# A change to a kernel

A Trainium2 kernel in raw Bass. Each change is traced through the code before it is run; then its result is given, and at the end why.

## The inputs

From the reference program:

~~~python
D_MODEL = 1024
BATCH = 1
SEQ = 256
DEPTH = 2
CHUNK = 64
Q_BLOCK = 128
D_FF = 2816
C_CONV = 512
CONV_WIDTH = 31
N_HEADS = 8
NOPE_DIM = 64
ROPE_DIM = 32
QK_DIM = NOPE_DIM + ROPE_DIM
V_DIM = 64
Q_LORA = 256
KV_LORA = 256
ROPE_THETA = 10000.0
EPS = 1e-6
D_IN = 2 * C_CONV + Q_LORA + KV_LORA + ROPE_DIM + 2 * D_MODEL
kernel_name = 'hybrid_conformer_mla_gated'
_drawn_inputs = setup_inputs
def setup_inputs(seed: int = 0) -> dict:
    key = jax.random.key(seed)
    ks = jax.random.split(key, 32)
    def nrm(k, shape, fan_in):
        return jax.random.normal(k, shape, jnp.float32) * fan_in ** -0.5
    def gain(k, shape):
        return 1.0 + 0.05 * jax.random.normal(k, shape, jnp.float32)
    def small(k, shape, s):
        return s * jax.random.normal(k, shape, jnp.float32)
    x = jax.random.normal(ks[0], (BATCH, SEQ, D_MODEL), jnp.float32)
    offset = jax.random.randint(ks[1], (BATCH, 1), 0, 1024, dtype=jnp.int32)
    positions = offset + jnp.arange(SEQ, dtype=jnp.int32)[None, :]
    return {
        'x': x,
        'positions': positions,
        'ffn1_norm': gain(ks[2], (DEPTH, D_MODEL)),
        'ffn1_w_gate': nrm(ks[3], (DEPTH, D_MODEL, D_FF), D_MODEL),
        'ffn1_w_up': nrm(ks[4], (DEPTH, D_MODEL, D_FF), D_MODEL),
        'ffn1_w_down': nrm(ks[5], (DEPTH, D_FF, D_MODEL), D_FF),
        'mix_norm': gain(ks[6], (DEPTH, D_MODEL)),
        'w_in': nrm(ks[7], (DEPTH, D_MODEL, D_IN), D_MODEL),
        'gate_bias': small(ks[8], (DEPTH, 2, D_MODEL), 0.1),
        'conv_w': nrm(ks[9], (DEPTH, CONV_WIDTH, C_CONV), CONV_WIDTH),
        'conv_b': small(ks[10], (DEPTH, C_CONV), 0.02),
        'conv_ln_g': gain(ks[11], (DEPTH, C_CONV)),
        'conv_ln_b': small(ks[12], (DEPTH, C_CONV), 0.02),
        'w_conv_out': nrm(ks[13], (DEPTH, C_CONV, D_MODEL), C_CONV),
        'cq_norm': gain(ks[14], (DEPTH, Q_LORA)),
        'ckv_norm': gain(ks[15], (DEPTH, KV_LORA)),
        'w_uq': nrm(ks[16], (DEPTH, Q_LORA, N_HEADS * QK_DIM), Q_LORA),
        'w_ukv': nrm(ks[17], (DEPTH, KV_LORA, N_HEADS * (NOPE_DIM + V_DIM)), KV_LORA),
        'q_norm': gain(ks[18], (DEPTH, QK_DIM)),
        'k_norm': gain(ks[19], (DEPTH, QK_DIM)),
        'w_mla_out': nrm(ks[20], (DEPTH, N_HEADS * V_DIM, D_MODEL), N_HEADS * V_DIM),
        'w_out': nrm(ks[21], (DEPTH, D_MODEL, D_MODEL), D_MODEL),
        'ffn2_norm': gain(ks[22], (DEPTH, D_MODEL)),
        'ffn2_w_gate': nrm(ks[23], (DEPTH, D_MODEL, D_FF), D_MODEL),
        'ffn2_w_up': nrm(ks[24], (DEPTH, D_MODEL, D_FF), D_MODEL),
        'ffn2_w_down': nrm(ks[25], (DEPTH, D_FF, D_MODEL), D_FF),
    }
def setup_inputs(seed=0):
    import zlib
    import numpy as np
    out = dict(_drawn_inputs(seed))
    spreads = {}
    factors = {'gate_bias': 3.198,
     'conv_b': 2.993,
     'conv_ln_b': 6.404,
     'cq_norm': 8.0,
     'ckv_norm': 7.192,
     'q_norm': 8.0,
     'k_norm': 8.0}
    for name, (base, spread) in spreads.items():
        noise = np.random.default_rng([zlib.crc32(name.encode()), seed]).standard_normal(out[name].shape)
        drawn = base * np.exp(spread * noise) if base else spread * noise
        out[name] = __import__('jax').numpy.asarray(drawn.astype(out[name].dtype))
    for name, factor in factors.items():
        out[name] = (out[name] * factor).astype(out[name].dtype)
    return out
~~~

## The kernel

This version passes the check below. Parts that the changes do not touch are left out, as marked.

~~~python
from contextlib import ExitStack
import numpy as np
import concourse.bass as bass
from concourse import mybir
ALU = mybir.AluOpType
ACT = mybir.ActivationFunctionType
AX = mybir.AxisListType
F32 = mybir.dt.float32
F32R = mybir.dt.float32r
BF16 = mybir.dt.bfloat16
I32 = mybir.dt.int32
P = 128
DEPTH = 2
D = 1024
SEQ = 256
TT = SEQ // P
KD = D // P
F = 2816
FC = 256
NCH = F // FC
C = 512
CT = C // P
W = 31
H = 8
NOPE, ROPE, VD = 64, 32, 64
QK = NOPE + ROPE
# ... lines 27 to 35 left out
UNIT = 4 * PR
RAW = 3
RING = 6
LEAD = 5
U_FFN = 3 * NCH
U_MIX = 24
U_LAYER = 2 * U_FFN + U_MIX
UB = (0, U_FFN + U_MIX)
UM = U_FFN
# ... lines 45 to 56 left out
V_LG = V_CB + CT
V_LB = V_LG + CT
V_CQ = V_LB + CT
V_CKV = V_CQ + 2
V_QK = V_CKV + 2
V_N = V_QK + 2
def unit_gu(f, c, h):
    if isinstance(c, int) and c == 0:
        return UB[f] + h
    return (c - 1) * 3 + (UB[f] + 2 + h)
def unit_down(f, c):
    if isinstance(c, int) and c == NCH - 1:
        return UB[f] + U_FFN - 1
    return c * 3 + (UB[f] + 4)
# ... lines 71 to 76 left out
def trunk(nc, a):
    with ExitStack() as ctx:
        def sb(name, shape, dt=F32):
            return ctx.enter_context(nc.sbuf_tensor(name, shape, dt))
        def sem(name):
            return ctx.enter_context(nc.semaphore(name))
        raw = sb("raw", [P, RAW, UNIT])
        whi = sb("whi", [P, RING, UNIT], F32R)
        wlo = sb("wlo", [P, RING, UNIT], F32R)
        x = sb("x", [P, TT, D])
        hThi = sb("hThi", [P, KD, SEQ], F32R)
        hTlo = sb("hTlo", [P, KD, SEQ], F32R)
        gThi = sb("gThi", [P, 4, SEQ], F32R)
        gTlo = sb("gTlo", [P, 4, SEQ], F32R)
        htok = sb("htok", [P, TT * D])
        gain = sb("gain", [P, D])
# ... lines 93 to 96 left out
        cacc = sb("cacc", [P, CT, SEQ])
        qkT = sb("qkT", [P, 2, 2 * SEQ])
        pT = sb("pT", [P, 2, 3 * P])
        bias = sb("bias", [P, C])
        mask = sb("mask", [P, SEQ])
        ident = sb("ident", [P, P])
# ... lines 103 to 108 stand in the diff
        small = sb("small", [P, 96 + TT * ROPE])
        expo = sb("expo", [P, 1])
        zero = sb("zero", [P, C], BF16)
        ss = small[:, 0:2]
        ms = small[:, 2:4]
        rs = small[:, 4:6]
# ... lines 115 to 123 left out
        sgate = gates[:, 0, 0:TT * FC].rearrange("p (t f) -> p t f", t=TT)
        gu = gates[:, 1, 0:TT * FC].rearrange("p (t f) -> p t f", t=TT)
        pr = gates[:, :, 2 * D - PR:2 * D]
        junk = gates[:, :, 0:H * QK]
        qtok = htok[:, 0:TT * H * QK].rearrange("p (t h d) -> p t h d", t=TT, h=H)
        otok = gain[:, :].rearrange("p (t n) -> p t n", t=TT)
        diag = qkT[:, 0, 0:SEQ].rearrange("p (t n) -> p t n", t=TT)
        tail = htok[:, TT * H * QK:TT * D]
# ... lines 132 to 137 stand in the diff
        wlo_ready = sem("wlo_ready")
        unit_free = sem("unit_free")
# ... lines 140 to 145 stand in the diff
        const_ready = sem("const_ready")
        dve_const = sem("dve_const")
        rope_step = sem("rope_step")
        trig_ready = sem("trig_ready")
        x_new = sem("x_new")
        sq_ready = sem("sq_ready")
        ms_ready = sem("ms_ready")
        rs_ready = sem("rs_ready")
        h_ready = sem("h_ready")
        ntr = sem("ntr")
        nhi = sem("nhi")
        nlo = sem("nlo")
        gu_done = sem("gu_done")
        silu_ready = sem("silu_ready")
        gu_ready = sem("gu_ready")
        gtr = sem("gtr")
        ghi = sem("ghi")
        glo = sem("glo")
# ... lines 164 to 223 left out
        stored = sem("stored")
        wg = (a["ffn1_w_gate"], a["ffn2_w_gate"])
        wu = (a["ffn1_w_up"], a["ffn2_w_up"])
        wd = (a["ffn1_w_down"], a["ffn2_w_down"])
        norms = (a["ffn1_norm"], a["mix_norm"], a["ffn2_norm"])
        def unit_waits(eng, l, u):
            eng.wait_ge(wlo_ready, l * U_LAYER + u + (RAW + 1))
        def unit_released(eng, l, u):
            eng.wait_ge(unit_free, l * U_LAYER + u + (RING + 1))
        def per_ffn(l, f, c, t):
            return l * (4 * NCH) + c * TT + (2 * NCH * f + t + 1)
        def per_norm(l, n, t):
            return l * (3 * TT) + (n * TT + t + 1)
        def per_norm_half(l, n, t, h):
            return l * (6 * TT) + ((n * TT + t) * 2 + h + 1)
        def slot(u, n):
            return u % n
        def view(t, u0, n, k):
            return t[:, slot(u0, RING), 0:n].rearrange("p (k n) -> p k n", k=k)
        def q_pieces(t):
            if t == 0:
# ... lines 245 to 255 stand in the diff
            def place(l, u, u0, pairs):
                sp.wait_ge(wlo_ready, l * U_LAYER + u + 1)
                for dst, src in pairs:
                    sp.dma_start(dst, src).then_inc(raw_landed[slot(u0, RAW)], 16)
            def gate_up(l, f, c, c0, h):
                u0 = unit_gu(f, c0, h)
                dst = raw[:, slot(u0, RAW), 0:2048].rearrange("p (k g n) -> p k g n", k=4, g=2)
                rows = slice(4 * h * P, 4 * (h + 1) * P)
                cols = bass.ds(c * FC, FC)
                place(l, unit_gu(f, c, h), u0, [
                    (dst[:, :, g, :], w[l, rows, cols].rearrange("(k p) n -> p k n", p=P))
                    for g, w in enumerate((wg[f], wu[f]))])
            def down(l, f, c, c0):
                u0 = unit_down(f, c0)
# ... lines 270 to 284 stand in the diff
                    down(l, f, c - 1, c0 - 1)
                def last():
                    for c in (NCH - 2, NCH - 1):
                        pair(c, c)
                    down(l, f, NCH - 1, NCH - 1)
                chunks(sp, f, first, pair, last)
            def block_of(l, u, w, r0, k, c0, n):
                dst = raw[:, slot(u, RAW), 0:k * n].rearrange("p (k n) -> p k n", k=k)
                src = w[l, r0:r0 + k * P, c0:c0 + n].rearrange("(k p) n -> p k n", p=P)
                h = k // 2
                place(l, u, u, [(dst[:, h:k], src[:, h:k]), (dst[:, 0:h], src[:, 0:h])])
# ... lines 296 to 302 stand in the diff
                    sp.dma_start(qkg[:, n, :], w[bass.ds(l, 1), NOPE:QK].to_broadcast([P, ROPE])).then_inc(vec_landed, 16)
                for h in range(2):
                    block_of(l, UM + M_PR + h, a["w_in"], 4 * h * P, 4, O1, PR)
# ... lines 306 to 315 left out
                for h in range(2):
                    block_of(l, UM + M_MLA + h, a["w_mla_out"], 2 * h * P, 2, 0, D)
                for h in range(2):
                    block_of(l, UM + M_CO + h, a["w_conv_out"], 2 * h * P, 2, 0, D)
# ... lines 320 to 330 stand in the diff
            nc.gpsimd.memset(expo[:, :], -0.5).then_inc(const_ready, 1)
            nc.gpsimd.memset(mean_of[:, :], 1.0 / C).then_inc(const_ready, 1)
            pool.wait_ge(const_ready, 3)
            nc.gpsimd.affine_select(out=ident[:, :], in_=ident[:, :], compare_op=ALU.not_equal, fill=1.0,
# ... lines 335 to 337 left out
            def norm(l, n):
                for t in range(TT):
                    pool.wait_ge(ms_ready, per_norm(l, n, t))
                    root(rs[:, t:t + 1], ms[:, t:t + 1]).then_inc(rs_ready, 1)
            for l in range(DEPTH):
# ... lines 343 to 423 left out
                unit_waits(pool, l, POOL_FIRST - 1)
                for u in range(POOL_FIRST, POOL_LAST + 1):
                    n = USED[u]
                    pool.wait_ge(whi_ready, l * U_LAYER + u + 1)
                    nc.gpsimd.tensor_tensor(wlo[:, slot(u, RING), 0:n], raw[:, slot(u, RAW), 0:n],
                                            whi[:, slot(u, RING), 0:n].bitcast(F32),
                                            ALU.subtract).then_inc(wlo_ready, 1)
                pool.wait_ge(lnv_ready, l + 1)
                root(rs, ms).then_inc(lnr_ready, 1)
                norm(l, 2)
        @block.tensor
        def _(pe):
            def products(out, lhs, rhs, start, stop, skip=False):
                (lh, ll), (rh, rl) = lhs, rhs
                nc.tensor.matmul(out, lh, rh, start=start, stop=False, skip_group_check=skip)
                nc.tensor.matmul(out, lh, rl, start=False, stop=False, skip_group_check=skip)
                return nc.tensor.matmul(out, ll, rh, start=False, stop=stop, skip_group_check=skip)
            def keep_busy(n):
                for _ in range(n):
                    nc.tensor.matmul(bank[:, 4, :], zero[:, 0:P], zero[:, :], start=True, stop=True)
            def hT(k, t=None):
                s = slice(0, SEQ) if t is None else slice(t * P, (t + 1) * P)
                return hThi[:, k, s], hTlo[:, k, s]
            def gT(k, t):
                return gThi[:, k, t * P:(t + 1) * P], gTlo[:, k, t * P:(t + 1) * P]
# ... lines 449 to 477 stand in the diff
                        if t == 1:
# ... lines 479 to 484 stand in the diff
                        pe.wait_ge(nlo, per_norm_half(l, n, 1, 1))
                    else:
                        pe.wait_ge(glo, per_ffn(l, f, c - 1, t))
                    for k in range(2):
                        ins = nc.tensor.transpose(bank[:, 6 + t, k * P:(k + 1) * P], gu[:, t, k * P:(k + 1) * P],
                                                  ident[:, :])
                    ins.then_inc(gtr, 1)
                def down(c, c0, t, last=False):
# ... lines 493 to 517 stand in the diff
                    gate_up(c, c0, 1)
                    down(c - 1, c0 - 1, 0)
# ... lines 520 to 526 stand in the diff
                    gate_up(c, c, 1)
                    turn(c, 0)
                    down(c - 1, c - 1, 0)
# ... lines 530 to 537 stand in the diff
                    for k in range(2):
                        for t in range(TT):
                            o = (k * TT + t) * P
                            ins = nc.tensor.transpose(bank[:, 6 + j, o:o + P],
                                                      pr[:, t, (2 * j + k) * P:(2 * j + k + 1) * P], ident[:, :])
                    ins.then_inc(lat_tr, 1)
            def conv_in(l, j, base, b0, between=None):
                for g in range(2):
                    u = UM + base + g
                    unit_waits(pe, l, u)
# ... lines 548 to 554 left out
                    ins.then_inc(unit_free, 1)
# ... lines 556 to 576 left out
            def head_probs(l, h):
# ... lines 578 to 582 left out
                nc.tensor.transpose(bank[:, 6, 2 * P:3 * P], prob[:, 1, P:2 * P], ident[:, :]).then_inc(pt_done, 1)
# ... lines 584 to 617 left out
            def mixer(l):
# ... lines 619 to 730 left out
                rows_out(l, UM + M_WO, 4, hT, 0, 4, acc_done, between={3: lambda: y_turn(1)})
                pe.wait_ge(yt_lo, l * 4 + 4)
                rows_out(l, UM + M_WO, 4, hT, 1, 2, acc_done, between={3: lambda: norm(l, 2, 0)})
# ... lines 734 to 740 stand in the diff
                ffn(l, 1)
        @block.scalar
        def _(act):
            def split(l, u0, turns=0):
                n = (l * (U_LAYER // RAW) + turns + (u0 // RAW + 1)) * 32
                act.wait_ge(raw_landed[slot(u0, RAW)], n)
                act.wait_ge(unit_free, l * U_LAYER + turns * RAW + (u0 + 1))
                nc.scalar.activation(whi[:, slot(u0, RING), 0:USED[u0]], raw[:, slot(u0, RAW), 0:USED[u0]],
# ... lines 749 to 758 stand in the diff
                    nc.scalar.activation(hThi[:, 4 * h:4 * h + 4, t * P:(t + 1) * P],
                                         bank[:, 6 + h, :].rearrange("p (k n) -> p k n", k=4),
                                         ACT.Copy).then_inc(nhi, 1)
            def ffn(l, f):
                def silu(c, t):
                    if t == 0:
# ... lines 765 to 771 stand in the diff
                        unit_released(act, l, c * 3 + (UB[f] - 2))
                    nc.scalar.activation(gThi[:, (c0 % 2) * 2:(c0 % 2) * 2 + 2, t * P:(t + 1) * P],
                                         bank[:, 6 + t, 0:2 * P].rearrange("p (k n) -> p k n", k=2),
                                         ACT.Copy).then_inc(ghi, 1)
                def first():
# ... lines 777 to 782 left out
                def pair(c, c0, i=0):
                    u = UB[f] + 2 + 3 * c0
                    split(l, u, i)
                    silu(c, 0)
                    round_gu(c - 1, c0 - 1, 1)
                    split(l, u + 1, i)
                    silu(c, 1)
                    round_gu(c, c0, 0)
                    split(l, u + 2, i)
# ... lines 792 to 810 left out
            def mixer(l):
# ... lines 812 to 814 left out
                def load_bias(g):
                    act.dma_start(bias[:, :], a["gate_bias"][l, g // 2:g // 2 + 1, (g % 2) * C:(g % 2 + 1) * C]
                                  .to_broadcast([P, C])).then_inc(bias_landed, 16)
# ... lines 818 to 836 left out
                for j in range(2):
                    act.wait_ge(lat_tr, l * 2 + j + 1)
                    for k in range(2):
                        nc.scalar.activation(gThi[:, 2 * j + k, :], bank[:, 6 + j, k * SEQ:(k + 1) * SEQ], ACT.Copy,
                                             scale=vec[:, V_CQ + 2 * j + k:V_CQ + 2 * j + k + 1]).then_inc(lat_hi, 1)
                one()
                unit_released(act, l, UM + M_C01 + 1)
                nc.scalar.activation(cacc[:, 0:2, :].rearrange("p c n -> p (c n)"), bank[:, 5, :], ACT.Tanh,
                                     scale=0.5).then_inc(tanh_ready, 1)
# ... lines 846 to 883 left out
                nc.scalar.activation(cacc[:, 2:4, :].rearrange("p c n -> p (c n)"), bank[:, 1, :], ACT.Tanh,
                                     scale=0.5).then_inc(tanh_ready, 1)
                one()
                one()
                def head_copy(h):
                    act.wait_ge(qkt_done, l * H + h + 1)
                    for j in range(2):
                        nc.scalar.activation(qkT[0:QK, h % 2, j * SEQ:(j + 1) * SEQ],
                                             bank[0:QK, 4, j * SEQ:(j + 1) * SEQ], ACT.Copy,
                                             scale=vec[0:QK, V_QK + j:V_QK + j + 1]).then_inc(qkt_ready, 1)
# ... lines 894 to 899 left out
                def head_probs(h):
                    act.wait_ge(pt_done, l * H + h + 1)
                    nc.scalar.activation(pT[:, h % 2, :], bank[:, 6, 0:3 * P], ACT.Copy).then_inc(pt_ready, 1)
                def gate_tanh(g):
                    for t in range(TT):
                        act.wait_ge(gate_sum, l * 8 + (g * 2 + t + 1))
                        o = gates[:, t, g * C:(g + 1) * C]
                        nc.scalar.activation(o, o, ACT.Tanh, scale=0.5).then_inc(gate_ready, 1)
# ... lines 908 to 925 left out
                nc.scalar.activation(csq, cacc[:, :, :], ACT.Square).then_inc(csq_ready, 1)
                for t in range(TT):
                    act.wait_ge(ot_done, l * 2 + t + 1)
                    nc.scalar.activation(hThi[:, 0:4, t * P:(t + 1) * P],
                                         bank[:, 4 + t, :].rearrange("p (k n) -> p k n", k=4),
# ... lines 931 to 937 stand in the diff
                    nc.scalar.activation(cacc[:, ct, :], cacc[:, ct, :], ACT.Silu,
                                         scale=vec[:, V_LG + ct:V_LG + ct + 1],
                                         bias=vec[:, V_LB + ct:V_LB + ct + 1]).then_inc(act_silu, 1)
                act.wait_ge(act_silu, (l + 1) * CT)
                nc.scalar.activation(gThi[:, :, :], cacc[:, :, :], ACT.Copy).then_inc(c_hi, 1)
                one()
                one()
                for t in range(TT):
                    for h in range(2):
                        act.wait_ge(yt_done, l * 4 + t * 2 + h + 1)
                        nc.scalar.activation(hThi[:, 4 * h:4 * h + 4, t * P:(t + 1) * P],
                                             bank[:, 2 * t + h, :].rearrange("p (k n) -> p k n", k=4),
                                             ACT.Copy).then_inc(yt_hi, 1)
                    if t == 0:
# ... lines 952 to 976 stand in the diff
                dve.wait_ge(whi_ready, l * U_LAYER + turns * RAW + (u0 + 1))
                n = USED[u0]
                nc.vector.tensor_tensor(wlo[:, slot(u0, RING), 0:n], raw[:, slot(u0, RAW), 0:n],
                                        whi[:, slot(u0, RING), 0:n].bitcast(F32),
                                        ALU.subtract).then_inc(wlo_ready, 1)
            def rest(out, in_, hi):
                return nc.vector.tensor_tensor(out, in_, hi.bitcast(F32), ALU.subtract)
            def norm_scale(l, n, t):
                dve.wait_ge(sq_ready, per_norm(l, n, t))
                nc.vector.tensor_scalar(ms[:, t:t + 1], ss[:, t:t + 1], 1.0 / D, EPS, ALU.mult,
                                        ALU.add).then_inc(ms_ready, 1)
# ... lines 988 to 994 stand in the diff
            def norm_rest(l, n, t):
                for h in range(2):
                    dve.wait_ge(nhi, per_norm_half(l, n, t, h))
# ... lines 998 to 1003 stand in the diff
                else:
                    unit_released(dve, l, u_last)
                nc.vector.scalar_tensor_tensor(out=x[:, t, :], in0=bank[:, b0:b0 + 2, :].rearrange("p b n -> p (b n)"),
                                               scalar=0.5, in1=x[:, t, :], op0=ALU.mult,
                                               op1=ALU.add).then_inc(x_new, 1)
            def ffn(l, f):
                def mul(c, t):
# ... lines 1011 to 1018 stand in the diff
                    rest(gTlo[:, (c0 % 2) * 2:(c0 % 2) * 2 + 2, t * P:(t + 1) * P],
                         bank[:, 6 + t, 0:2 * P].rearrange("p (k n) -> p k n", k=2), o).then_inc(glo, 1)
                def pair(c, c0, i=0):
                    u = UB[f] + 2 + 3 * c0
                    split(l, u, i)
                    mul(c, 0)
                    rest_gu(c - 1, c0 - 1, 1)
                    split(l, u + 1, i)
                    mul(c, 1)
                    rest_gu(c, c0, 0)
                    split(l, u + 2, i)
                split(l, UB[f] + 2)
                mul(0, 0)
                split(l, UB[f] + 3)
                mul(0, 1)
                rest_gu(0, 0, 0)
                split(l, UB[f] + 4)
                with dve.Fori(0, (NCH - 3) // 2) as i:
                    pair(i * 2 + 1, 1, i * 2)
                    pair(i * 2 + 2, 2, i * 2)
                pair(NCH - 2, NCH - 2)
                c = NCH - 1
                if f == 0:
                    split(l, UB[f] + 2 + 3 * c)
                else:
                    split(l, UB[f] + U_FFN - 1)
                mul(c, 0)
                rest_gu(c - 1, c - 1, 1)
                if f == 0:
                    split(l, UB[f] + 3 + 3 * c)
                mul(c, 1)
                rest_gu(c, c, 0)
                if f == 0:
                    split(l, UB[f] + 4 + 3 * c)
                rest_gu(c, c, 1)
            def mixer(l):
# ... lines 1055 to 1140 left out
                def head_max(h):
# ... lines 1142 to 1147 left out
                    nc.vector.tensor_tensor_reduce(out=prob[:, 0, 0:P], in0=bank[:, 5, 0:P], in1=mask[:, P:2 * P],
                                                   scale=neg_qscale[:, h:h + 1], scalar=3e38, op0=ALU.add,
                                                   op1=ALU.min, accum_out=neg_max[:, 0:1]).then_inc(max_ready, 1)
                    nc.vector.tensor_tensor_reduce(out=prob[:, 1, :], in0=bank[:, 5, P:3 * P], in1=mask[:, :],
                                                   scale=neg_qscale[:, H + h:H + h + 1], scalar=3e38, op0=ALU.add,
# ... lines 1153 to 1205 left out
                for t in range(TT):
                    nc.vector.tensor_scalar(diag[:, t, :], ident[:, :], rs[:, t:t + 1], float(C), ALU.mult,
                                            ALU.mult).then_inc(diag_ready, 1)
                dve.wait_ge(lnb_done, l + 1)
                nc.vector.tensor_tensor(cacc[:, :, :], cacc[:, :, :],
                                        bank[:, 6:7, 0:SEQ].to_broadcast([P, CT, SEQ]),
                                        ALU.mult).then_inc(ln_ready, 1)
                unit_waits(dve, l, POOL_LAST)
# ... lines 1214 to 1218 left out
                rest(gTlo[:, :, :], cacc[:, :, :], gThi[:, :, :]).then_inc(c_lo, 1)
# ... lines 1220 to 1224 left out
                for t in range(TT):
# ... lines 1226 to 1232 left out
                    for h in range(2):
                        o = gates[:, t, h * C:(h + 1) * C]
                        nc.vector.tensor_tensor(o, o, gates[:, t, D + h * C:D + (h + 1) * C],
                                                ALU.add).then_inc(y_ready, 1)
                    for h in range(2):
                        dve.wait_ge(yt_hi, l * 4 + t * 2 + h + 1)
                        rest(hTlo[:, 4 * h:4 * h + 4, t * P:(t + 1) * P],
                             bank[:, 2 * t + h, :].rearrange("p (k n) -> p k n", k=4),
                             hThi[:, 4 * h:4 * h + 4, t * P:(t + 1) * P]).then_inc(yt_lo, 1)
# ... lines 1242 to 1245 left out
            nc.vector.memset(zero[:, :], 0.0).then_inc(dve_const, 1)
            nc.vector.memset(mask[:, :], 0.0).then_inc(dve_const, 1)
            nc.vector.memset(cu[:, :, 0:W - 1], 0.0)
            dve.wait_ge(dve_const, 2)
# ... lines 1250 to 1283 stand in the diff
def kernel(**inputs):
    import concourse.bacc as bacc
    from concourse.bass_utils import run_bass_kernel_spmd
# ... lines 1287 to 1303 left out
~~~

## The check

Each version is built for the chip and then run in the instruction-level simulator with its race detector on. The run must end, and the outputs must be finite and agree with the reference within bounds. A version can fail by a data race, a semaphore race, a deadlock, NaN or inf, wrong values, a read of memory that it has not written, or a refusal by the build. The simulator fills memory that was never written with NaN and refuses most reads of bytes that still belong to an earlier tile.

## Change 1, to the kernel above

~~~diff
--- before.py
+++ after.py
@@ -103,6 +103,7 @@
         mean_of = sb("mean_of", [P, P])
         vec = sb("vec", [P, V_N])
         qkg = sb("qkg", [P, 2, ROPE])
+        fgain = sb("fgain", [P, DEPTH, 2, KD])
         posi = sb("posi", [P, TT], I32)
         ang = sb("ang", [P, 4, TT, HALF])
         cossin = sb("cossin", [P, 2, TT, HALF])
@@ -132,6 +133,7 @@
         rot = tail.rearrange("p (j t h d) -> p j t h d", j=2, t=TT, h=H)
         prob = tail.rearrange("p (t k) -> p t k", t=TT)
         csq = cu[:, :, W - 1:W - 1 + SEQ]
+        gain_rows = cacc[0:2 * DEPTH * KD, 0, 0:P]
         bank = ctx.enter_context(nc.psum_tensor("bank", [P, 8, 512], F32))
         raw_landed = [sem(f"raw_landed{i}") for i in range(RAW)]
         whi_ready = sem("whi_ready")
@@ -140,6 +142,14 @@
         small_landed = sem("small_landed")
         x_landed = [sem(f"x_landed{t}") for t in range(TT)]
         gain_landed = sem("gain_landed")
+        fgain_landed = sem("fgain_landed")
+        fgain_turned = sem("fgain_turned")
+        fgain_ready = sem("fgain_ready")
+        first_landed = [sem(f"first_landed{h}") for h in range(2)]
+        first_hi = sem("first_hi")
+        first_lo = sem("first_lo")
+        last_half = sem("last_half")
+        last_new = sem("last_new")
         bias_landed = sem("bias_landed")
         vec_landed = sem("vec_landed")
         vec_used = sem("vec_used")
@@ -245,11 +255,11 @@
                 return (bank[:, 0, :], 0, 512), (bank[:, 1, 0:256], 512, H * QK)
             return (bank[:, 1, 256:512], 0, 256), (bank[:, 2, :], 256, H * QK)
         block = ctx.enter_context(nc.Block())
-        def chunks(eng, f, first, pair, last):
+        def chunks(eng, f, first, pair, last, c0=1):
             first()
             with eng.Fori(0, (NCH - 3) // 2) as i:
-                pair(i * 2 + 1, 1)
-                pair(i * 2 + 2, 2)
+                pair(i * 2 + c0, c0)
+                pair(i * 2 + c0 + 1, c0 + 1)
             last()
         @block.sync
         def _(sp):
@@ -270,15 +280,26 @@
                 dst = raw[:, slot(u0, RAW), 0:2048].rearrange("p (k n) -> p k n", k=2)
                 place(l, unit_down(f, c), u0, [
                     (dst[:, k, :], wd[f][l, bass.ds(c * FC + k * P, P), :]) for k in range(2)])
-            def load_gain(l, n):
-                sp.wait_ge(h_ready, l * (3 * TT) + (n * TT + 1))
-                sp.dma_start(gain[:, :], norms[n][bass.ds(l, 1), :].to_broadcast([P, D])).then_inc(gain_landed, 16)
+            def first_units(h):
+                u0 = unit_gu(0, 0, h)
+                dst = raw[:, slot(u0, RAW), 0:2048].rearrange("p (k g n) -> p k g n", k=4, g=2)
+                sp.wait_ge(wlo_ready, u0 + 1)
+                for q, landed in enumerate((first_landed[h], raw_landed[slot(u0, RAW)])):
+                    rows = slice((4 * h + 2 * q) * P, (4 * h + 2 * q + 2) * P)
+                    for g, w in enumerate((wg[0], wu[0])):
+                        sp.dma_start(dst[:, 2 * q:2 * q + 2, g, :],
+                                     w[0, rows, 0:FC].rearrange("(k p) n -> p k n", p=P)).then_inc(landed, 16)
+            def load_gain(l):
+                sp.dma_start(gain[:, :], norms[1][bass.ds(l, 1), :].to_broadcast([P, D])).then_inc(gain_landed, 16)
             def ffn(l, f):
                 def first():
-                    gate_up(l, f, 0, 0, 0)
-                    if f == 0:
-                        load_gain(l, 0)
-                    gate_up(l, f, 0, 0, 1)
+                    if l == 0 and f == 0:
+                        first_units(0)
+                        first_units(1)
+                        sp.dma_start(x[:, 1, :], a["x"][0, P:SEQ, :]).then_inc(x_landed[1], 16)
+                    else:
+                        gate_up(l, f, 0, 0, 0)
+                        gate_up(l, f, 0, 0, 1)
                 def pair(c, c0):
                     gate_up(l, f, c, c0, 0)
                     gate_up(l, f, c, c0, 1)
@@ -296,7 +317,7 @@
             sp.dma_start(x[:, 0, :], a["x"][0, 0:P, :]).then_inc(x_landed[0], 16)
             for l in range(DEPTH):
                 ffn(l, 0)
-                load_gain(l, 1)
+                load_gain(l)
                 sp.wait_ge(vec_used, l + 1)
                 sp.dma_start(vec[:, :], a["vec"][l]).then_inc(vec_landed, 16)
                 for n, w in enumerate((a["q_norm"], a["k_norm"])):
@@ -320,11 +341,13 @@
                 for h in range(4):
                     block_of(l, UM + M_WO + h, a["w_out"], 2 * h * P, 2, 0, D)
                 ffn(l, 1)
-            for t in range(TT):
-                sp.wait_ge(x_new, TT + 6 * DEPTH - (TT - 1 - t))
-                sp.dma_start(a["out"][0, t * P:(t + 1) * P, :], x[:, t, :]).then_inc(stored, 16)
-            sp.wait_ge(gain_landed, 16 * 3 * DEPTH)
-            sp.wait_ge(stored, 16 * TT)
+            sp.wait_ge(x_new, 6 * DEPTH + 1)
+            sp.dma_start(a["out"][0, 0:P, :], x[:, 0, :]).then_inc(stored, 16)
+            for h in range(2):
+                sp.wait_ge(last_new, h + 1)
+                sp.dma_start(a["out"][0, P:SEQ, h * 512:(h + 1) * 512], x[:, 1, h * 512:(h + 1) * 512]).then_inc(stored, 16)
+            sp.wait_ge(gain_landed, 16 * DEPTH)
+            sp.wait_ge(stored, 16 * 3)
         @block.gpsimd
         def _(pool):
             nc.gpsimd.memset(ident[:, :], 0.0).then_inc(const_ready, 1)
@@ -449,29 +472,36 @@
             def wt(u0, n, k, row, cols):
                 return view(whi, u0, n, k)[:, row, cols], view(wlo, u0, n, k)[:, row, cols]
             def norm(l, n, t):
-                if n == 0 and t == 0:
-                    keep_busy(12)
-                pe.wait_ge(h_ready, l * (3 * TT) + (n * TT + t + 2))
+                if n == 1:
+                    pe.wait_ge(h_ready, l * TT + t + 1)
+                else:
+                    pe.wait_ge(x_new, l * 6 + (n * TT + t + 1))
+                    if l == 0 and n == 0:
+                        pe.wait_ge(x_landed[t], 16)
                 for h in range(2):
                     if t:
                         pe.wait_ge(nlo, per_norm_half(l, n, 0, h))
                     for k in range(4):
-                        o = t * D + (4 * h + k) * P
-                        ins = nc.tensor.transpose(bank[:, 6 + h, k * P:(k + 1) * P], htok[:, o:o + P], ident[:, :])
+                        o = (4 * h + k) * P
+                        rows = htok[:, t * D + o:t * D + o + P] if n == 1 else x[:, t, o:o + P]
+                        ins = nc.tensor.transpose(bank[:, 6 + h, k * P:(k + 1) * P], rows, ident[:, :])
                     ins.then_inc(ntr, 1)
-                if n == 0 and t == 0:
-                    keep_busy(5)
             def ffn(l, f):
                 n = 2 * f
-                def gate_up(c, c0, t):
+                def gate_up(c, c0, t, between=None):
                     if not isinstance(c, int) or c > 0:
                         pe.wait_ge(gu_ready, per_ffn(l, f, c - 1, t))
                     for h in range(2):
                         if isinstance(c, int) and c == 0:
                             pe.wait_ge(nlo, per_norm_half(l, n, t, h))
-                        if t == 0:
+                        startup = isinstance(c, int) and (l, f, c, t) == (0, 0, 0, 0)
+                        if startup:
+                            pe.wait_ge(first_lo, h + 1)
+                        elif t == 0:
                             unit_waits(pe, l, unit_gu(f, c, h))
                         for k in range(4):
+                            if startup and k == 2:
+                                unit_waits(pe, l, unit_gu(f, c, h))
                             ins = products(bank[:, 4 + t, :], hT(4 * h + k, t),
                                            wt(unit_gu(f, c0, h), 2048, 4, k, slice(0, 2 * FC)),
                                            start=(h == 0 and k == 0), stop=(h == 1 and k == 3))
@@ -479,6 +509,8 @@
                             ins.then_inc(unit_free, 1)
                         elif h == 1:
                             ins.then_inc(gu_done, 1)
+                        if between and h == 0:
+                            between()
                 def turn(c, t):
                     pe.wait_ge(gu_ready, per_ffn(l, f, c, t))
                     if isinstance(c, int) and c == 0:
@@ -493,25 +525,31 @@
                     pe.wait_ge(glo, per_ffn(l, f, c, t))
                     if t == 0:
                         unit_waits(pe, l, unit_down(f, c))
-                    for k in range(2):
-                        for m in range(2):
-                            ins = products(bank[:, 2 * t + m, :], gT((c0 % 2) * 2 + k, t),
-                                           wt(unit_down(f, c0), 2048, 2, k, slice(m * 512, (m + 1) * 512)),
-                                           start=False, stop=last and k == 1, skip=True)
+                    final = last and (l, f, t) == (DEPTH - 1, 1, 1)
+                    order = [(k, m) for m in range(2) for k in range(2)] if final else [
+                        (k, m) for k in range(2) for m in range(2)]
+                    for k, m in order:
+                        ins = products(bank[:, 2 * t + m, :], gT((c0 % 2) * 2 + k, t),
+                                       wt(unit_down(f, c0), 2048, 2, k, slice(m * 512, (m + 1) * 512)),
+                                       start=(isinstance(c, int) and c == 0 and k == 0),
+                                       stop=last and k == 1, skip=True)
+                        if final and (k, m) == (1, 0):
+                            ins.then_inc(last_half, 1)
                     if t == 1:
                         ins.then_inc(unit_free, 1)
                     elif last:
                         ins.then_inc(acc_done, 1)
                 def first():
-                    if f == 0:
+                    if l == 0 and f == 0:
                         norm(l, n, 0)
-                    gate_up(0, 0, 0)
-                    norm(l, n, 1)
-                    for b in range(4):
-                        nc.tensor.matmul(bank[:, b, :], zero[:, 0:P], zero[:, :], start=True, stop=False,
-                                         skip_group_check=True)
+                        keep_busy(3)
+                        gate_up(0, 0, 0)
+                        norm(l, n, 1)
+                    else:
+                        gate_up(0, 0, 0, between=lambda: norm(l, n, 1))
                     gate_up(0, 0, 1)
                     turn(0, 0)
+                    pair(1, 1)
                 def pair(c, c0):
                     gate_up(c, c0, 0)
                     turn(c - 1, 1)
@@ -520,7 +558,6 @@
                     turn(c, 0)
                     down(c - 1, c0 - 1, 1)
                 def last():
-                    pair(NCH - 2, NCH - 2)
                     c = NCH - 1
                     gate_up(c, c, 0)
                     turn(c - 1, 1)
@@ -530,8 +567,11 @@
                     turn(c, 1)
                     down(c, c, 0, last=True)
                     down(c - 1, c - 1, 1)
+                    if f == 1 and l + 1 < DEPTH:
+                        pe.wait_ge(glo, per_ffn(l, f, c, 1))
+                        norm(l + 1, 0, 0)
                     down(c, c, 1, last=True)
-                chunks(pe, f, first, pair, last)
+                chunks(pe, f, first, pair, last, c0=2)
             def latents_turn(l):
                 for j in range(2):
                     pe.wait_ge(pr_norm, l + 1)
@@ -734,7 +774,11 @@
             pe.sem_inc(unit_free, RING)
             pe.wait_ge(const_ready, 4)
             pe.wait_ge(dve_const, 1)
-            keep_busy(10)
+            keep_busy(6)
+            pe.wait_ge(fgain_landed, 16 * 2 * DEPTH)
+            nc.tensor.transpose(bank[:, 0, 0:2 * DEPTH * KD], gain_rows, ident[0:2 * DEPTH * KD, 0:2 * DEPTH * KD]
+                                ).then_inc(fgain_turned, 1)
+            keep_busy(4)
             for l in range(DEPTH):
                 ffn(l, 0)
                 mixer(l)
@@ -749,10 +793,31 @@
                                      ACT.Copy).then_inc(whi_ready, 1)
             def norm_squares(l, n, t):
                 act.wait_ge(x_new, l * 6 + (n * TT + t + 1))
-                if n == 0:
+                if l == 0 and n == 0:
                     act.wait_ge(x_landed[t], 16)
                 nc.scalar.activation(htok[:, t * D:(t + 1) * D], x[:, t, :], ACT.Square,
                                      accum_out=ss[:, t:t + 1]).then_inc(sq_ready, 1)
+            def first_split(u, q):
+                if q == 0:
+                    act.wait_ge(first_landed[u], 32)
+                else:
+                    act.wait_ge(raw_landed[slot(u, RAW)], 32)
+                act.wait_ge(unit_free, u + 1)
+                cols = slice(q * 1024, (q + 1) * 1024)
+                nc.scalar.activation(whi[:, slot(u, RING), cols], raw[:, slot(u, RAW), cols],
+                                     ACT.Copy).then_inc(whi_ready if q else first_hi, 1)
+            def gained_round(l, n, t, h):
+                act.wait_ge(ntr, per_norm_half(l, n, t, h))
+                act.wait_ge(fgain_ready, 1)
+                for k in range(4 * h, 4 * h + 4):
+                    ins = nc.scalar.activation(hThi[:, k, t * P:(t + 1) * P],
+                                               bank[:, 6 + h, (k - 4 * h) * P:(k - 4 * h + 1) * P], ACT.Copy,
+                                               scale=fgain[:, l, n // 2, k:k + 1])
+                ins.then_inc(nhi, 1)
+            def ffn_norm(l, n, t):
+                for h in range(2):
+                    gained_round(l, n, t, h)
+                norm_squares(l, n, t)
             def norm_round(l, n, t):
                 for h in range(2):
                     act.wait_ge(ntr, per_norm_half(l, n, t, h))
@@ -765,7 +830,10 @@
                         act.wait_ge(gu_done, l * (2 * NCH) + c + (NCH * f + 1))
                     else:
                         unit_released(act, l, unit_gu(f, c, 1))
-                    nc.scalar.activation(sgate[:, t, :], bank[:, 4 + t, 0:FC], ACT.Silu).then_inc(silu_ready, 1)
+                    if isinstance(c, int) and c == 0:
+                        act.wait_ge(rs_ready, per_norm(l, 2 * f, t))
+                    nc.scalar.activation(sgate[:, t, :], bank[:, 4 + t, 0:FC], ACT.Silu,
+                                         scale=rs[:, t:t + 1]).then_inc(silu_ready, 1)
                 def round_gu(c, c0, t):
                     act.wait_ge(gtr, per_ffn(l, f, c, t))
                     if not (isinstance(c, int) and c == 0):
@@ -931,7 +999,6 @@
                                          ACT.Copy).then_inc(ot_hi, 1)
                 gate_tanh(3)
                 one()
-                act.dma_start(gain[:, :], norms[2][bass.ds(l, 1), :].to_broadcast([P, D])).then_inc(gain_landed, 16)
                 load_tables(ACT.Silu, 89)
                 act.wait_ge(ln_ready, l + 1)
                 for ct in range(CT):
@@ -952,25 +1019,38 @@
                         one()
                         one()
                 assert next(s) == UB[1] + 2
+            for l in range(DEPTH):
+                for f in range(2):
+                    act.dma_start(gain_rows[(2 * l + f) * KD:(2 * l + f + 1) * KD, :],
+                                  norms[2 * f][l].rearrange("(k p) -> k p", p=P)).then_inc(fgain_landed, 16)
             for t in range(TT):
                 act.dma_start(posi[:, t:t + 1], a["positions"][0, t * P:(t + 1) * P].unsqueeze(1)
                               ).then_inc(small_landed, 16)
-            act.wait_ge(x_landed[0], 16)
-            act.dma_start(x[:, 1, :], a["x"][0, P:SEQ, :]).then_inc(x_landed[1], 16)
+            act.wait_ge(fgain_turned, 1)
+            nc.scalar.activation(fgain.rearrange("p l f k -> p (l f k)"), bank[:, 0, 0:2 * DEPTH * KD],
+                                 ACT.Copy).then_inc(fgain_ready, 1)
             for l in range(DEPTH):
-                for n, (stage, lead) in enumerate(((lambda: ffn(l, 0), 0), (lambda: mixer(l), UM),
-                                                   (lambda: ffn(l, 1), UB[1]))):
-                    for t in range(TT):
-                        norm_squares(l, n, t)
-                        if n == 0 and t == 0:
-                            split(l, 0)
-                        norm_round(l, n, t)
-                        if n == 0 and t == 0:
-                            split(l, 1)
-                    if n == 1:
-                        for u in range(lead + 2, lead + LEAD):
-                            split(l, u)
-                    stage()
+                if l == 0:
+                    for h in range(2):
+                        gained_round(0, 0, 0, h)
+                        for q in range(2):
+                            first_split(h, q)
+                    norm_squares(0, 0, 0)
+                else:
+                    split(l, 0)
+                    ffn_norm(l, 0, 0)
+                    split(l, 1)
+                ffn_norm(l, 0, 1)
+                ffn(l, 0)
+                for t in range(TT):
+                    norm_squares(l, 1, t)
+                    norm_round(l, 1, t)
+                for u in range(UM + 2, UM + LEAD):
+                    split(l, u)
+                mixer(l)
+                for t in range(TT):
+                    ffn_norm(l, 2, t)
+                ffn(l, 1)
         @block.vector
         def _(dve):
             def split(l, u0, turns=0):
@@ -988,7 +1068,7 @@
             def norm_apply(l, n, t):
                 dve.wait_ge(rs_ready, per_norm(l, n, t))
                 if t == 0:
-                    dve.wait_ge(gain_landed, l * 48 + 16 * (n + 1))
+                    dve.wait_ge(gain_landed, l * 16 + 16)
                 nc.vector.scalar_tensor_tensor(out=htok[:, t * D:(t + 1) * D], in0=x[:, t, :],
                                                scalar=rs[:, t:t + 1], in1=gain[:, :], op0=ALU.mult,
                                                op1=ALU.mult).then_inc(h_ready, 1)
@@ -998,6 +1078,25 @@
                     rest(hTlo[:, 4 * h:4 * h + 4, t * P:(t + 1) * P],
                          bank[:, 6 + h, :].rearrange("p (k n) -> p k n", k=4),
                          hThi[:, 4 * h:4 * h + 4, t * P:(t + 1) * P]).then_inc(nlo, 1)
+            def first_split(u, q):
+                if q == 0:
+                    dve.wait_ge(first_hi, u + 1)
+                else:
+                    dve.wait_ge(whi_ready, u + 1)
+                cols = slice(q * 1024, (q + 1) * 1024)
+                nc.vector.tensor_tensor(wlo[:, slot(u, RING), cols], raw[:, slot(u, RAW), cols],
+                                        whi[:, slot(u, RING), cols].bitcast(F32),
+                                        ALU.subtract).then_inc(wlo_ready if q else first_lo, 1)
+            def gained_rest(l, n, t, h):
+                dve.wait_ge(nhi, per_norm_half(l, n, t, h))
+                dve.wait_ge(fgain_ready, 1)
+                for k in range(4 * h, 4 * h + 4):
+                    ins = nc.vector.scalar_tensor_tensor(out=hTlo[:, k, t * P:(t + 1) * P],
+                                                         in0=bank[:, 6 + h, (k - 4 * h) * P:(k - 4 * h + 1) * P],
+                                                         scalar=fgain[:, l, n // 2, k:k + 1],
+                                                         in1=hThi[:, k, t * P:(t + 1) * P].bitcast(F32),
+                                                         op0=ALU.mult, op1=ALU.subtract)
+                ins.then_inc(nlo, 1)
             def residual(l, stage, t, b0, u_last):
                 if t == 0:
                     dve.wait_ge(acc_done, l * 3 + stage + 1)
@@ -1011,8 +1110,11 @@
                     dve.wait_ge(silu_ready, per_ffn(l, f, c, t))
                     if not (isinstance(c, int) and c == 0):
                         dve.wait_ge(gtr, per_ffn(l, f, c - 1, t))
-                    nc.vector.tensor_tensor(gu[:, t, :], sgate[:, t, :], bank[:, 4 + t, FC:2 * FC],
-                                            ALU.mult).then_inc(gu_ready, 1)
+                    if isinstance(c, int) and c == 0:
+                        dve.wait_ge(rs_ready, per_norm(l, 2 * f, t))
+                    nc.vector.scalar_tensor_tensor(out=gu[:, t, :], in0=bank[:, 4 + t, FC:2 * FC],
+                                                   scalar=rs[:, t:t + 1], in1=sgate[:, t, :], op0=ALU.mult,
+                                                   op1=ALU.mult).then_inc(gu_ready, 1)
                 def rest_gu(c, c0, t):
                     dve.wait_ge(ghi, per_ffn(l, f, c, t))
                     o = gThi[:, (c0 % 2) * 2:(c0 % 2) * 2 + 2, t * P:(t + 1) * P]
@@ -1250,34 +1352,50 @@
             nc.vector.memset(mask[0:CHUNK, P + CHUNK:2 * P], MASKED)
             dve.sem_inc(wlo_ready, RAW)
             dve.sem_inc(vec_used, 1)
-            dve.sem_inc(h_ready, 1)
             dve.sem_inc(x_new, TT)
             for l in range(DEPTH):
-                def norm(n, t):
-                    norm_scale(l, n, t)
-                    norm_apply(l, n, t)
-                    norm_rest(l, n, t)
-                for t in range(TT):
-                    norm_scale(l, 0, t)
-                    norm_apply(l, 0, t)
-                    if t == 0:
-                        split(l, 0)
-                    norm_rest(l, 0, t)
-                    if t == 0:
-                        split(l, 1)
+                def rest_of(n, t):
+                    for h in range(2):
+                        gained_rest(l, n, t, h)
+                if l == 0:
+                    for h in range(2):
+                        gained_rest(0, 0, 0, h)
+                        for q in range(2):
+                            first_split(h, q)
+                    norm_scale(0, 0, 0)
+                else:
+                    split(l, 0)
+                    rest_of(0, 0)
+                    residual(l - 1, 2, 1, 2, UB[1] + U_FFN - 1)
+                    norm_scale(l, 0, 0)
+                    split(l, 1)
+                rest_of(0, 1)
+                norm_scale(l, 0, 1)
                 ffn(l, 0)
                 for t in range(TT):
                     residual(l, 0, t, 2 * t, UB[0] + U_FFN - 1)
-                    norm(1, t)
+                    norm_scale(l, 1, t)
+                    norm_apply(l, 1, t)
+                    norm_rest(l, 1, t)
                 for u in range(UM + 2, UM + LEAD):
                     split(l, u)
                 mixer(l)
-                for t in range(TT):
-                    residual(l, 1, t, 4 - 2 * t, UM + U_MIX - 1)
-                    norm(2, t)
+                residual(l, 1, 0, 4, UM + U_MIX - 1)
+                rest_of(2, 0)
+                residual(l, 1, 1, 2, UM + U_MIX - 1)
+                norm_scale(l, 2, 0)
+                rest_of(2, 1)
+                norm_scale(l, 2, 1)
                 ffn(l, 1)
-                for t in range(TT):
-                    residual(l, 2, t, 2 * t, UB[1] + U_FFN - 1)
+                residual(l, 2, 0, 0, UB[1] + U_FFN - 1)
+            for h in range(2):
+                if h == 0:
+                    dve.wait_ge(last_half, 1)
+                else:
+                    unit_released(dve, DEPTH - 1, UB[1] + U_FFN - 1)
+                o = x[:, 1, h * 512:(h + 1) * 512]
+                nc.vector.scalar_tensor_tensor(out=o, in0=bank[:, 2 + h, :], scalar=0.5, in1=o, op0=ALU.mult,
+                                               op1=ALU.add).then_inc(last_new, 1)
 _BIG = ["x", "positions", "ffn1_norm", "ffn1_w_gate", "ffn1_w_up", "ffn1_w_down", "mix_norm", "w_in", "gate_bias",
         "w_conv_out", "w_uq", "w_ukv", "q_norm", "k_norm", "w_mla_out", "w_out", "ffn2_norm", "ffn2_w_gate",
         "ffn2_w_up", "ffn2_w_down"]
~~~

### Trace

1. Hunks in order.
 - New SBUF `fgain` [128,2,2,8]; `gain_rows` = 32 partitions of `cacc`; nine new semaphores.
 - `chunks` gets a base `c0`.
 - SP: `first_units`, `x[:,1]` moved to SP, `load_gain` only for norm 1, final stores split.
 - PE `norm` transposes `x` for norms 0 and 2; `gate_up` gets `startup` and `between`; `down` carries `start`; zero matmuls on banks 0-3 removed; next layer's first norm placed before the last `down`.
 - PE prologue transposes `gain_rows` into bank 0.
 - ACT and DVE: `gained_round`, `gained_rest`, `first_split`, `rs` applied in `silu` and `mul`, residuals reordered, final residual in halves.

2. Gains. Four DMAs fill `cacc` rows (2l+f)*8+k, and `fgain_landed` reaches 64 = `16 * 2 * DEPTH`. PE transposes [32,128] into `bank[:, 0, 0:32]`; the column order l,f,k matches the `fgain` view. ACT reads bank 0 after `fgain_turned`; ACT and DVE users wait `fgain_ready`. Does PE overwrite bank 0 before ACT reads it? The next write is `down(0,0,0)` behind `glo`, behind ACT's `ghi`, later in ACT's FIFO. Closed. Whether left-out lines touch `cacc` during startup is not visible.

3. Startup halves. The 2048 columns are k*512+g*256+n, so q=0 is columns 0:1024 and q=1 is 1024:2048, as `cols` says. `first_landed[h]` reaches 32 and `raw_landed[slot]` also 32, which keeps `split`'s multiples of 32. DVE q=0 waits `first_hi`, q=1 waits `whi_ready`; only q=1 raises `wlo_ready`. PE uses k=0,1 after `first_lo >= h+1` and k=2,3 after `unit_waits`. SP refills slot 0 at `wlo_ready >= 4`, after both DVE halves in FIFO order.

4. Startup waits. PE norm(0,0,0) needs `x_new >= 1` (2 given) and `x_landed[0]`. ACT order is round h0, halves of unit 0, round h1, halves of unit 1, squares; DVE has the same order. PE then needs nlo 1, first_lo 1, nlo 2, first_lo 2. No cycle. Norm(0,0,1) reuses bank 6+h after `nlo` of t=0, which follows ACT's read too.

5. Loop. NCH=11 gives four trips. PE: c=0 and 1 in `first`, then pairs 2,3 ... 8,9, then 10 in `last`. A trip moves 6 units = RING, and c0 = 2,3 keeps the ring slot and parity; for c=9, c0=3, unit offsets 26,27 and 8,9 agree mod 6. ACT and DVE still run pairs 1..8, then 9: the same event order.

6. Do banks 0-3 start their accumulation correctly without the zero matmuls? `pair(1, 1)` has integer c, so `down(0, 0, t)` gets `start=True` at k=0 for banks 2t and 2t+1, once each. The Trainium skill's PSUM page says such a matmul clears the bits of its whole bank; each group here owns its bank and the later matmuls add. The pass over k=1 and symbolic c gives False. Banks 2,3 still awaited by DVE `residual(0,2,1)` are protected, since `glo` of chunk 0 is raised later by DVE.

7. Norm algebra. hThi+hTlo now hold x*gain transposed, and the product is missing rs per token. Tokens are partitions in bank 4+t, so `scale=rs` inside Silu and `scalar=rs` on the up half restore it. Both engines wait `rs_ready` at c=0. Does Pool overwrite rs while ACT reads it? Norm 1's rs follows `ms_ready`, after DVE's last `mul`, which waited the last `silu_ready`. The ms slot is likewise safe because `mul(0,t)` saw Pool's `rs_ready`.

8. x_new values, l=0: 2 initially; 3,4 after stage 0; 5,6 after the mixer; 7 and 8 after stage 2. PE norm(0,2,0) waits 5, inside the t=1 output row, while DVE's t=0 residual needs only `acc_done`. Norm(0,2,1) waits 6, after gate_up h=0; DVE's t=1 residual needs `unit_free` from a row already issued. `rest_of(2,0)` before it needs only ntr of t=0. Bank 4 is rewritten after nlo, later in DVE order than `residual(l,1,0,4)`. hThi t=0 is replaced after `ntr`; the TensorE page says matmuls finish in program order.

9. Layer change. PE issues down(10,0), down(9,1), waits `glo(10,1)`, then norm(1,0,0) on banks 6,7, waiting x_new 7. DVE can give it: `residual(0,2,0)` needs acc_done 3, already issued. Then down(10,1) frees the last unit. DVE: split(1,0), needing ACT's split of unit 90, whose ring predecessor 84 was freed after chunk 8; rest_of; `residual(0,2,1)` at unit_free 96; this gives 8, which norm(1,0,1) wants. ACT squares t=0 at 7. Every wait has its increment upstream.

10. Removed waits around `gain` and `h_ready`. `h_ready` is now raised only by norm 1: l*2+t+1, as PE waits. `load_gain(1)` overwrites `otok`; SP first passed `wlo_ready` waits of layer 1's first FFN, after layer 0's mixer and its readers. `gain_landed` is 16 then 32, matching `l * 16 + 16` and the final wait. `htok` squares for norms 0 and 2 have no reader now.

11. Ending. In the last down the order is (0,0),(1,0),(0,1),(1,1); `last_half` rides on (1,0), completing bank 2 while PE writes bank 3. x_new ends at 2+6+4+1 = 13 = `6 * DEPTH + 1`. Three stores give 48. The first-half residual touches columns 0:512 only, and its store waits `last_new` 1.

12. Operands: `gained_rest` has one PSUM tensor and one SBUF tensor, all at partition 0; `mul` likewise. `fgain` adds 128 bytes; the total cannot be formed because lines 93 to 96 are left out.

13. Nothing traced fails. The riskiest new access is the early norm(1,0,0) into banks 6,7, closed by `pe.wait_ge(glo, per_ffn(l, f, c, 1))` and x_new 7. What remains is unseen startup use of `cacc` and space. The forecast is a pass.

Verdict before the run: it passes the check (chance of passing: 82 in 100).

### Result

The version passed the check. It also gave the right result on a Trainium2 chip.

## Why change 1 passed

A near version failed with a semaphore race:

~~~text
SemaphoreRace: Activation (I-5143) waits for semaphore $113 first_landed >= 32, which can be met by SP (I-54) (incremented it to 16), SP (I-55) (incremented it to 32) and also by SP (I-59) (incremented it to 48), SP (I-60) (incremented it to 64): on hardware the wait may pass after either.
~~~

From that version to this one:

~~~diff
--- before.py
+++ after.py
@@ -146,5 +146,5 @@
         fgain_turned = sem("fgain_turned")
         fgain_ready = sem("fgain_ready")
-        first_landed = sem("first_landed")
+        first_landed = [sem(f"first_landed{h}") for h in range(2)]
         first_hi = sem("first_hi")
         first_lo = sem("first_lo")
@@ -285,5 +285,5 @@
                 dst = raw[:, slot(u0, RAW), 0:2048].rearrange("p (k g n) -> p k g n", k=4, g=2)
                 sp.wait_ge(wlo_ready, u0 + 1)
-                for q, landed in enumerate((first_landed, raw_landed[slot(u0, RAW)])):
+                for q, landed in enumerate((first_landed[h], raw_landed[slot(u0, RAW)])):
                     rows = slice((4 * h + 2 * q) * P, (4 * h + 2 * q + 2) * P)
                     for g, w in enumerate((wg[0], wu[0])):
@@ -800,5 +800,5 @@
             def first_split(u, q):
                 if q == 0:
-                    act.wait_ge(first_landed, 32 * (u + 1))
+                    act.wait_ge(first_landed[u], 32)
                 else:
                     act.wait_ge(raw_landed[slot(u, RAW)], 32)
~~~

The easiest place to break is the startup staging. `first_units(0)` and `first_units(1)` both run before ACT has consumed anything: their `sp.wait_ge(wlo_ready, u0 + 1)` needs only 1 and 2, and `dve.sem_inc(wlo_ready, RAW)` gives 3. Both early pairs of loads can therefore be in flight together.

In this version `first_landed` is a list. Two DMAs add 16 each to `first_landed[h]`, and `act.wait_ge(first_landed[u], 32)` needs exactly the full increments of that unit's two loads.

The near version used one `first_landed` for both units, with `32 * (u + 1)`. The message says that the wait for 32 can be met by I-54 and I-55, and also by I-59 and I-60, which are likely unit 1's early pair. ACT could then round columns 0:1024 of unit 0 before they had landed.

The rule comes from the message and from the Trainium skill's page on DMA: DMAs in flight that share a semaphore can fill each other's counts, because their engines finish independently. The later halves use `raw_landed[slot(u0, RAW)]`, which differs for units 0 and 1. The next user of slot 0 waits for `wlo_ready` at 4, so it comes after unit 0's `wlo` subtraction.

The trace in hindsight. The forecast was right. Step 3 decided the place that matters: it counts 32 on `first_landed[h]` for each unit, though it does not say what one shared semaphore would do.

Step 9 is false in "84 was freed after chunk 8": UB[1] is 57, so unit 84 has offset 27, the second gate/up unit of chunk 9, released by that chunk's `gate_up`. The conclusion stands, since chunk 9's `gate_up` precedes the early norm.

These counts recompute: 96 for layer 0's last `unit_free`, 13 for `x_new`, 48 for the stores.

Steps 2, 12 and 13 left the startup use of `cacc` and the space total to left-out lines. The pass settles both for the check, and the chip result was also right.

To carry over. When a change issues loads for several buffers before the first is consumed, check that each wait's threshold can be reached only by its own loads; cumulative thresholds on one shared DMA semaphore do not show that.
